# Semaphore offsets for turn, decay, state and output waits, and the move of the last layer-norm bias load to the scalar engine's queue

A Trainium2 kernel in raw Bass, reviewed for correctness before it was run.

## The reference

~~~python
import math
import jax, jax.numpy as jnp
from jax import lax
import numpy as np
D_MODEL = 1024
BATCH = 1
SEQ = 1024
DEPTH = 1
POOL_WINDOWS = (2, 4, 8, 16)
POOL_GROUPS = len(POOL_WINDOWS)
POOL_WIDTH = D_MODEL
POOL_GROUP_DIM = POOL_WIDTH // POOL_GROUPS
SSM_EXPAND = 2
SSM_INNER = SSM_EXPAND * D_MODEL
SSM_HEAD_DIM = 64
SSM_HEADS = SSM_INNER // SSM_HEAD_DIM
SSM_GROUPS = 8
SSM_HEADS_PER_GROUP = SSM_HEADS // SSM_GROUPS
SSM_STATE = 128
SSM_CONV = 4
SSM_CHUNK = 128
SSM_CONV_DIM = SSM_INNER + 2 * SSM_GROUPS * SSM_STATE
SSM_NORM_GROUP = SSM_INNER // SSM_GROUPS
N_BRANCHES = 2
SPLITS = (
    POOL_WIDTH,
    POOL_WIDTH + SSM_INNER,
    POOL_WIDTH + SSM_INNER + SSM_CONV_DIM,
    POOL_WIDTH + SSM_INNER + SSM_CONV_DIM + SSM_HEADS,
    POOL_WIDTH + SSM_INNER + SSM_CONV_DIM + SSM_HEADS + D_MODEL,
)
IN_COLS = POOL_WIDTH + SSM_INNER + SSM_CONV_DIM + SSM_HEADS + N_BRANCHES * D_MODEL
PEER_HEADS = 8
PEER_KEYS = 128
PEER_EXPERTS = PEER_KEYS * PEER_KEYS
PEER_QUERY = 256
PEER_HALF = PEER_QUERY // 2
PEER_TOPK = 16
PEER_BLOCK = 128
DN_ALPHA = (2.0 * DEPTH) ** 0.25
DN_BETA = (8.0 * DEPTH) ** -0.25
LN_EPS = 1e-5
RMS_EPS = 1e-5
kernel_name = "hybrid_pool_ssd_peer_deepnorm"
def layer_norm(x, g, b):
    xf = x.astype(jnp.float32)
    mu = jnp.mean(xf, axis=-1, keepdims=True)
    xc = xf - mu
    var = jnp.mean(xc * xc, axis=-1, keepdims=True)
    return (xc * lax.rsqrt(var + LN_EPS) * g.astype(jnp.float32) + b.astype(jnp.float32)).astype(x.dtype)
def pool_mixer(u, pool_w, pool_scale):
    b, l, _ = u.shape
    uf = u.astype(jnp.float32).reshape(b, l, POOL_GROUPS, POOL_GROUP_DIM)
    cs = jnp.cumsum(uf, axis=1)
    pos = jnp.arange(1, l + 1, dtype=jnp.float32)
    means = []
    for gi, w in enumerate(POOL_WINDOWS):
        c = cs[:, :, gi]
        lagged = jnp.pad(c, ((0, 0), (w, 0), (0, 0)))[:, :l]
        count = jnp.minimum(pos, float(w))[None, :, None]
        means.append((c - lagged) / count)
    pooled = jnp.stack(means, axis=2) - uf
    mixed = jnp.einsum('blgc,gcd->blgd', pooled, pool_w.astype(jnp.float32))
    return (mixed.reshape(b, l, POOL_WIDTH) * pool_scale.astype(jnp.float32)).astype(u.dtype)
def causal_depthwise_conv(v, w, bias):
    out = lax.conv_general_dilated(
        v, w[:, None, :], window_strides=(1,), padding=[(SSM_CONV - 1, 0)],
        dimension_numbers=('NWC', 'WIO', 'NWC'), feature_group_count=v.shape[-1])
    return out + bias
def seg_decay(acum):
    q = acum.shape[-1]
    mask = jnp.tril(jnp.ones((q, q), dtype=bool))
    diff = acum[..., :, None] - acum[..., None, :]
    return jnp.exp(jnp.where(mask, diff, -jnp.inf))
def ssd_scan(x, dt, a, bmat, cmat):
    b, l = x.shape[0], x.shape[1]
    nc = l // SSM_CHUNK
    G, R, P, N, Q = SSM_GROUPS, SSM_HEADS_PER_GROUP, SSM_HEAD_DIM, SSM_STATE, SSM_CHUNK
    xd = (x.astype(jnp.float32) * dt[..., None]).reshape(b, nc, Q, G, R, P)
    adt = (dt * a).reshape(b, nc, Q, G, R)
    acum = jnp.cumsum(adt, axis=2).transpose(0, 1, 3, 4, 2)
    bc = bmat.astype(jnp.float32).reshape(b, nc, Q, G, N)
    cc = cmat.astype(jnp.float32).reshape(b, nc, Q, G, N)
    lmat = seg_decay(acum)
    cb = jnp.einsum('bclgn,bcsgn->bcgls', cc, bc)
    y_diag = jnp.einsum('bcgls,bcgrls,bcsgrp->bclgrp', cb, lmat, xd)
    decay_states = jnp.exp(acum[..., -1:] - acum)
    states = jnp.einsum('bclgn,bcgrl,bclgrp->bcgrpn', bc, decay_states, xd)
    chunk_decay = jnp.exp(acum[..., -1])
    def step(h, inp):
        st, dc = inp
        return h * dc[..., None, None] + st, h
    h0 = jnp.zeros((b, G, R, P, N), jnp.float32)
    _, prev = lax.scan(step, h0, (jnp.moveaxis(states, 1, 0), jnp.moveaxis(chunk_decay, 1, 0)))
    prev = jnp.moveaxis(prev, 0, 1)
    y_off = jnp.einsum('bclgn,bcgrpn,bcgrl->bclgrp', cc, prev, jnp.exp(acum))
    return (y_diag + y_off).reshape(b, l, SSM_HEADS, P)
def ssm_mixer(z, xbc, dt_raw, conv_w, conv_b, dt_bias, a_log, d_skip, norm_w, out_w):
    b, l, _ = z.shape
    xbc = jax.nn.silu(causal_depthwise_conv(xbc, conv_w, conv_b))
    xs = xbc[..., :SSM_INNER].reshape(b, l, SSM_HEADS, SSM_HEAD_DIM)
    bm = xbc[..., SSM_INNER:SSM_INNER + SSM_GROUPS * SSM_STATE].reshape(b, l, SSM_GROUPS, SSM_STATE)
    cm = xbc[..., SSM_INNER + SSM_GROUPS * SSM_STATE:].reshape(b, l, SSM_GROUPS, SSM_STATE)
    dt = jax.nn.softplus(dt_raw.astype(jnp.float32) + dt_bias.astype(jnp.float32))
    a = -jnp.exp(a_log.astype(jnp.float32))
    y = ssd_scan(xs, dt, a, bm, cm)
    y = y + d_skip.astype(jnp.float32)[:, None] * xs.astype(jnp.float32)
    y = y.reshape(b, l, SSM_INNER) * jax.nn.silu(z.astype(jnp.float32))
    yg = y.reshape(b, l, SSM_GROUPS, SSM_NORM_GROUP)
    yg = yg * lax.rsqrt(jnp.mean(yg * yg, axis=-1, keepdims=True) + RMS_EPS)
    y = (yg.reshape(b, l, SSM_INNER) * norm_w.astype(jnp.float32)).astype(z.dtype)
    return y @ out_w
def peer(x, w_q, sub_keys, expert_u, expert_v):
    b, l, d = x.shape
    t = b * l
    xt = x.reshape(t, d)
    q = (xt @ w_q).reshape(t, PEER_HEADS, 2, PEER_HALF).astype(jnp.float32)
    s = jnp.einsum('thkc,knc->thkn', q, sub_keys.astype(jnp.float32))
    top_s, top_i = lax.top_k(s, PEER_TOPK)
    cand_s = top_s[:, :, 0, :, None] + top_s[:, :, 1, None, :]
    cand_i = top_i[:, :, 0, :, None] * PEER_KEYS + top_i[:, :, 1, None, :]
    best_s, best_pos = lax.top_k(cand_s.reshape(t, PEER_HEADS, PEER_TOPK * PEER_TOPK), PEER_TOPK)
    expert_idx = jnp.take_along_axis(cand_i.reshape(t, PEER_HEADS, PEER_TOPK * PEER_TOPK), best_pos, axis=-1)
    gate = jax.nn.softmax(best_s, axis=-1)
    nb = t // PEER_BLOCK
    def block(args):
        xb, ib, gb = args
        h = jnp.einsum('td,thkd->thk', xb, expert_u[ib])
        act = (jax.nn.gelu(h.astype(jnp.float32), approximate=False) * gb).astype(xb.dtype)
        return jnp.einsum('thk,thkd->td', act, expert_v[ib])
    out = lax.map(block, (xt.reshape(nb, PEER_BLOCK, d),
                          expert_idx.reshape(nb, PEER_BLOCK, PEER_HEADS, PEER_TOPK),
                          gate.reshape(nb, PEER_BLOCK, PEER_HEADS, PEER_TOPK)))
    return out.reshape(b, l, d)
def setup_inputs(seed: int = 0) -> dict:
    key = jax.random.key(seed)
    ks = jax.random.split(key, 20)
    f32 = jnp.float32
    nrm = lambda k, shape, scale: jax.random.normal(k, shape, f32) * scale
    dt0 = jnp.exp(jax.random.uniform(ks[6], (DEPTH, SSM_HEADS), f32)
                  * (math.log(0.1) - math.log(0.001)) + math.log(0.001))
    return {
        "x": nrm(ks[0], (BATCH, SEQ, D_MODEL), 1.0),
        "w_in": nrm(ks[1], (DEPTH, D_MODEL, IN_COLS), D_MODEL ** -0.5),
        "pool_w": nrm(ks[2], (DEPTH, POOL_GROUPS, POOL_GROUP_DIM, POOL_GROUP_DIM), POOL_GROUP_DIM ** -0.5),
        "pool_scale": 1.0 + nrm(ks[3], (DEPTH, POOL_WIDTH), 0.02),
        "conv_w": nrm(ks[4], (DEPTH, SSM_CONV, SSM_CONV_DIM), SSM_CONV ** -0.5),
        "conv_b": nrm(ks[5], (DEPTH, SSM_CONV_DIM), 0.02),
        "dt_bias": dt0 + jnp.log(-jnp.expm1(-dt0)),
        "a_log": jnp.log(jax.random.uniform(ks[7], (DEPTH, SSM_HEADS), f32, 1.0, 16.0)),
        "d_skip": 1.0 + nrm(ks[8], (DEPTH, SSM_HEADS), 0.02),
        "ssm_norm_w": 1.0 + nrm(ks[9], (DEPTH, SSM_INNER), 0.02),
        "ssm_out": nrm(ks[10], (DEPTH, SSM_INNER, D_MODEL), SSM_INNER ** -0.5),
        "w_out": nrm(ks[11], (DEPTH, D_MODEL, D_MODEL), D_MODEL ** -0.5 * DN_BETA),
        "ln1_g": 1.0 + nrm(ks[12], (DEPTH, D_MODEL), 0.02),
        "ln1_b": nrm(ks[13], (DEPTH, D_MODEL), 0.02),
        "w_q": nrm(ks[14], (DEPTH, D_MODEL, PEER_HEADS * PEER_QUERY), D_MODEL ** -0.5),
        "sub_keys": nrm(ks[15], (DEPTH, 2, PEER_KEYS, PEER_HALF), PEER_HALF ** -0.5),
        "expert_u": nrm(ks[16], (DEPTH, PEER_EXPERTS, D_MODEL), D_MODEL ** -0.5),
        "expert_v": nrm(ks[17], (DEPTH, PEER_EXPERTS, D_MODEL), DN_BETA),
        "ln2_g": 1.0 + nrm(ks[18], (DEPTH, D_MODEL), 0.02),
        "ln2_b": nrm(ks[19], (DEPTH, D_MODEL), 0.02),
    }
def reference(x, w_in, pool_w, pool_scale, conv_w, conv_b, dt_bias, a_log, d_skip, ssm_norm_w,
              ssm_out, w_out, ln1_g, ln1_b, w_q, sub_keys, expert_u, expert_v, ln2_g, ln2_b):
    h = x
    for i in range(DEPTH):
        proj = h @ w_in[i]
        pool_in, z, xbc, dt_raw, g_pool, g_ssm = jnp.split(proj, SPLITS, axis=-1)
        a_out = pool_mixer(pool_in, pool_w[i], pool_scale[i])
        m_out = ssm_mixer(z, xbc, dt_raw, conv_w[i], conv_b[i], dt_bias[i], a_log[i],
                          d_skip[i], ssm_norm_w[i], ssm_out[i])
        merged = jax.nn.sigmoid(g_pool) * a_out + jax.nn.sigmoid(g_ssm) * m_out
        h = layer_norm(DN_ALPHA * h + merged @ w_out[i], ln1_g[i], ln1_b[i])
        h = layer_norm(DN_ALPHA * h + peer(h, w_q[i], sub_keys[i], expert_u[i], expert_v[i]),
                       ln2_g[i], ln2_b[i])
    return h
_drawn_inputs = setup_inputs
def setup_inputs(seed=0):
    import zlib
    import numpy as np
    out = dict(_drawn_inputs(seed))
    spreads = {}
    factors = {'pool_scale': 3.237, 'd_skip': 3.517, 'ssm_norm_w': 2.791, 'ln2_g': 2.907, 'ln2_b': 2.842}
    for name, (base, spread) in spreads.items():
        noise = np.random.default_rng([zlib.crc32(name.encode()), seed]).standard_normal(out[name].shape)
        drawn = base * np.exp(spread * noise) if base else spread * noise
        out[name] = __import__('jax').numpy.asarray(drawn.astype(out[name].dtype))
    for name, factor in factors.items():
        out[name] = (out[name] * factor).astype(out[name].dtype)
    return out
~~~

## The kernel before

This version passed the check below.

Parts that the change does not touch are left out, as marked.

~~~python
from contextlib import ExitStack
import concourse.bass as bass
from concourse import mybir
ALU = mybir.AluOpType
ACT = mybir.ActivationFunctionType
AX = mybir.AxisListType
F32 = mybir.dt.float32
U32 = mybir.dt.uint32
ds = bass.ds
P = 128
SEQ = 1024
D = 1024
KD = D // P
T = 256
NT = T // P
NC = SEQ // T
WINDOWS = (2, 4, 8, 16)
HALO = 16
INNER = 2 * D
HEADS = 32
HD = 64
GROUPS = 8
HG = HEADS // GROUPS
GW = HG * HD
TAPS = 4
PH = 8
KEYS = 128
TOPK = 16
UNITS = NT * PH
NCAND = sum(TOPK // (i + 1) for i in range(TOPK))
ALPHA = 2.0 ** 0.25
EPS = 1e-5
NEG = -1e30
LOWEST = -3.4028234663852886e38
RING = 4
AJ = 4
BA, BC, BW, BD = 8 * AJ, 12, 4, 8
BLOCKS = BA + BC + BW + BD
MA, MC, MW, MD = 8, 8, 4, 8
MAINS = AJ * MA + MC + MW + MD
TA, TW, TD = 6, 4, 8
TURNS = AJ * TA + TW + TD
ROWS = 8
def build(nc, x, xt, wblocks, wdt, poolw, pscale, convw, convb, dtb, alog, dskip, normw,
          ln1g, ln1b, ln2g, ln2b, subkt, eu, ev, out):
    with ExitStack() as ctx:
        def sb(name, shape, dt=F32):
            return ctx.enter_context(nc.sbuf_tensor(name, shape, dt))
        def pb(name):
            return ctx.enter_context(nc.psum_tensor(name, [P, 512], F32))
        def sem(name):
            return ctx.enter_context(nc.semaphore(name))
# ... lines 53 to 63 left out
        lng1, lnb1 = sb("lng1", [P, D]), sb("lnb1", [P, D])
        lng2, lnb2 = sb("lng2", [P, D]), sb("lnb2", [P, D])
        cw = sb("cw", [P, AJ * 4 * 2, TAPS])
        cbias = sb("cbias", [P, AJ * 4 * 2])
# ... lines 68 to 82 left out
        BT, CT = sb("BT", [P, 2, T]), sb("CT", [P, 2, T])
# ... lines 84 to 100 left out
        NTH = NT * HEADS
# ... lines 102 to 140 left out
        const_dma = sem("const_dma")
        const_made = sem("const_made")
        dve_ready = sem("dve_ready")
        a_made = sem("a_made")
        w_ready = [sem(f"w_ready{r}") for r in range(RING)]
        block_done = sem("block_done")
        xt_ready = sem("xt_ready")
        pw_ready = sem("pw_ready")
        xres_ready = sem("xres_ready")
        main_free = sem("main_free")
        turn_ready = sem("turn_ready")
        turn_free = sem("turn_free")
        conv_raw, conv_out, conv_act = sem("conv_raw"), sem("conv_out"), sem("conv_act")
        pool_raw, pool_done = sem("pool_raw"), sem("pool_done")
        dt_proj, dt_abs, dt_exp, dt_u, dt_ln = (sem(n) for n in ("dt_proj", "dt_abs", "dt_exp", "dt_u", "dt_ln"))
        adt_ready, acum_ready, dec_in, dec_ready = (sem(n) for n in ("adt_ready", "acum_ready", "dec_in", "dec_ready"))
        adtc_ready = sem("adtc_ready")
        l_ready, lexp_ready = sem("l_ready"), sem("lexp_ready")
        cb_ready, m_done = sem("cb_ready"), sem("m_done")
        y_ready, y_free, st_ready, st_used = sem("y_ready"), sem("y_free"), sem("st_ready"), sem("st_used")
        rms_in, rms_sqrt, rms_rstd = sem("rms_in"), sem("rms_sqrt"), sem("rms_rstd")
        yn_ready = sem("yn_ready")
        pair_merged = sem("pair_merged")
        ln1_var, ln1_std, h_ready = sem("ln1_var"), sem("ln1_std"), sem("h_ready")
        topk_done = sem("topk_done")
        sm_in, sm_exp = sem("sm_in"), sem("sm_exp")
        idx_ready = sem("idx_ready")
        row_ready = [sem(f"row_ready{r}") for r in range(ROWS)]
        row_free = sem("row_free")
        gelu_ready = sem("gelu_ready")
        ln2_var, ln2_std, out_ready, out_done = (sem(n) for n in ("ln2_var", "ln2_std", "out_ready", "out_done"))
        BANKS = 2
        CONV = 2
        TURNED = 2
        NCONST = 13
        def spread(ap, n):
            s = list(ap.shape)
            return ap.unsqueeze(len(s)).to_broadcast(s + [n])
        def heads(table, t, j, gg):
            return table[:, ds(t * HEADS + j * 2 * HG + gg * HG, HG)]
        def weave(slots, front, per_slot=1):
            for _ in slots:
                for _ in range(per_slot):
                    next(front, None)
            for _ in front:
                pass
        def emptied(eng, c, m):
            eng.wait_ge(main_free, c * MAINS + m + BANKS)
        def unturned(eng, c, m):
            eng.wait_ge(turn_free, c * TURNS + m + BANKS)
        block = ctx.enter_context(nc.Block())
        @block.sync
        def _(sp):
            for dst_, src in ((wdt_s[:, :, :], wdt), (subk[:, :, :], subkt), (cw[:, :, :], convw),
                              (cbias[:, :], convb), (psc[:, :], pscale), (nw[:, :], normw),
                              (dtb_s[:, :], dtb.to_broadcast([P, HEADS])),
                              (a_s[:, :], alog.to_broadcast([P, HEADS])),
                              (dsk[:, :], dskip.to_broadcast([P, HEADS])),
                              (lng1[:, :], ln1g.to_broadcast([P, D])), (lnb1[:, :], ln1b.to_broadcast([P, D])),
                              (lng2[:, :], ln2g.to_broadcast([P, D])), (lnb2[:, :], ln2b.to_broadcast([P, D]))):
                sp.dma_start(dst_, src).then_inc(const_dma, 16)
            def load_blocks(c, b):
                for r in range(RING):
                    sp.wait_ge(block_done, c * BLOCKS + b + r + 1)
                    sp.dma_start(ring[r][:, :, :], wblocks[ds(b + r, 1), :, :].rearrange("o p (k n) -> (o p) k n", k=KD)
                                 ).then_inc(w_ready[r], 16)
            def load_xt(c):
                sp.dma_start(xT[:, :, :], xt[:, :, ds(c * T, T)]).then_inc(xt_ready, 16)
            def superchunk(c):
                with sp.Fori(0, AJ) as j:
                    load_blocks(c, j * 8)
                    sp.wait_ge(turn_ready, c * TURNS + (j - 1) * TA + 4 + TURNED)
                    sp.dma_start(pw[:, :, :], poolw[ds(j, 1), :, :, :].rearrange("o p k n -> (o p) k n")
                                 ).then_inc(pw_ready, 16)
                    load_blocks(c, j * 8 + 4)
                with sp.Fori(0, 2) as m:
                    load_blocks(c, BA + m * 4)
                sp.wait_ge(turn_ready, c * TURNS + AJ * TA + TURNED)
                sp.dma_start(xres, x[ds(c * T, T), :].rearrange("(t p) d -> p t d", p=P)).then_inc(xres_ready, 16)
                with sp.Fori(0, 4) as m:
                    load_blocks(c, BA + 8 + m * 4)
            load_xt(0)
            with sp.Fori(0, NC - 1) as c:
                superchunk(c)
                load_xt(c + 1)
            superchunk(NC - 1)
        @block.gpsimd
        def _(pool):
            pool.memset(ones[:, :], 1.0).then_inc(const_made, 1)
            pool.memset(mask[:, :, :], 0.0).then_inc(const_made, 1)
            pool.wait_ge(const_dma, 16 * NCONST)
            pool.memset(ident[:, :], 0.0).then_inc(const_made, 1)
            pool.wait_ge(const_made, 3)
# ... lines 234 to 245 left out
            pool.reg_mov(count, 1)
            with pool.Fori(0, NC * UNITS // 2) as pair:
                for b in range(2):
                    for table in (eu, ev):
                        for k in range(TOPK):
                            n = pool.snap(count)
                            if table is eu and k == 0:
                                pool.wait_ge(idx_ready, pair * 2 + b + 1)
                            pool.wait_ge(row_free, n)
                            pool.reg_add(count, count, 1)
                            pool.indirect_dma_start(rows[k % ROWS][:, :], None, table,
                                                    bass.IndirectOffsetOnAxis(ap=icur[b][:, k:k + 1], axis=0)
                                                    ).then_inc(row_ready[k % ROWS], 16)
        @block.tensor
        def _(pe):
            def block_in(c, turns, n):
                pe.wait_ge(w_ready[n % RING], (c * (BLOCKS // RING) + turns + n // RING + 1) * 16)
                return ring[n % RING]
            def bank(c, m, n):
                pe.wait_ge(main_free, c * MAINS + m + n + 1)
                return main[n % 2]
            def turn_bank(c, m, n):
                pe.wait_ge(turn_free, c * TURNS + m + n + 1)
                return turn[n % 2]
            def channels(dst_, w, src):
                for ct in range(2):
                    for k in range(KD):
                        last = pe.matmul(dst_[:, ct * T:(ct + 1) * T], w[:, k, ct * P:(ct + 1) * P], src[:, k, :],
                                         start=(k == 0), stop=(k == KD - 1))
                return last
            def tokens(dst_, w, src):
                for t in range(NT):
                    for k in range(KD):
                        last = pe.matmul(dst_[:, t * 256:(t + 1) * 256], src[:, k, t * P:(t + 1) * P], w[:, k, :],
                                         start=(k == 0), stop=(k == KD - 1))
                return last
            def dt_stage(c):
                pe.wait_ge(st_used, c * 4 * AJ)
                for t in range(NT):
                    for k in range(KD):
                        last = pe.matmul(stbank[:, 256 + t * HEADS:256 + (t + 1) * HEADS], xT[:, k, t * P:(t + 1) * P],
                                         wdt_s[:, k, :], start=(k == 0), stop=(k == KD - 1))
                last.then_inc(dt_proj, 1)
                pe.wait_ge(adt_ready, c + 1)
                pe.matmul(stbank[:, 320:320 + NTH], upper[:, :], adt[:, :], start=True, stop=True)
                pe.matmul(stbank[:, 384:384 + NTH], ones[:, :], adt[:, :], start=True, stop=True).then_inc(acum_ready, 1)
            def scan_scores(c, j, s):
                t, gg = s // 2, s % 2
                n = c * 4 * AJ + j * 4 + s
                pe.wait_ge(m_done, n + 2)
                pe.matmul(cbbank[:, 0:P], BT[:, gg, t * P:(t + 1) * P], CT[:, gg, t * P:(t + 1) * P],
                          start=True, stop=True).then_inc(cb_ready, 1)
                pe.wait_ge(lexp_ready, n)
                pe.matmul(lbank[:, :], ident[:, :], mask[:, :, :].rearrange("p h l -> p (h l)"), start=True, stop=False,
                          skip_group_check=True)
                for h in range(HG):
                    last = pe.matmul(lbank[:, h * P:(h + 1) * P],
                                     adtc[:, t, gg * HG + h:gg * HG + h + 1].to_broadcast([P, P]), upper[:, :],
                                     start=False, stop=(h == HG - 1), skip_group_check=True)
                last.then_inc(l_ready, 1)
            def scan_outputs(c, j, s):
                t, gg = s // 2, s % 2
                n = c * 4 * AJ + j * 4 + s
                pe.wait_ge(m_done, n + 3)
                pe.wait_ge(y_free, n + 1)
                if s >= 2:
                    pe.wait_ge(st_used, n - 1)
                pe.matmul(ybank[:, GW:2 * GW], CT[:, gg, t * P:(t + 1) * P],
                          state[:, ds(j * 2 * GW + gg * GW, GW)], start=True, stop=True)
                for h in range(HG):
                    last = pe.matmul(ybank[:, h * HD:(h + 1) * HD], mm[:, s % 2, h, :],
                                     xd[:, s % 2, h * HD:(h + 1) * HD], start=True, stop=True)
                last.then_inc(y_ready, 1)
                pe.wait_ge(st_used, n)
                pe.matmul(stbank[:, 0:GW], btok[:, t, gg * P:(gg + 1) * P], xdd[:, s % 2, :],
                          start=True, stop=True).then_inc(st_ready, 1)
            def front(c):
                pe.wait_ge(xt_ready, (c + 1) * 16)
                dt_stage(c)
                with pe.Fori(0, AJ) as j:
                    for n in range(8):
                        w = block_in(c, j * (8 // RING), n)
                        dst_ = bank(c, j * MA, n)
                        last = (tokens if n in (4, 5) else channels)(dst_, w, xT)
                        last.then_inc(block_done, 1)
                    conv0 = c * 4 * AJ + j * 4 + CONV
                    pe.wait_ge(conv_act, conv0 + 2)
                    for t in range(NT):
                        dst_ = turn_bank(c, j * TA, t)
                        for ct in range(4):
                            last = pe.transpose(dst_[:, ct * P:(ct + 1) * P], xs[:, ct, t * P:(t + 1) * P], ident[:, :])
                        last.then_inc(turn_ready, 1)
                    pe.wait_ge(conv_act, conv0 + 4)
                    dst_ = turn_bank(c, j * TA, 2)
                    for t in range(NT):
                        for ct in range(2):
                            last = pe.transpose(dst_[:, t * 256 + ct * P:t * 256 + (ct + 1) * P],
                                                BT[:, ct, t * P:(t + 1) * P], ident[:, :])
                    last.then_inc(turn_ready, 1)
                    pe.wait_ge(pw_ready, (c * AJ + j + 1) * 16)
                    pe.wait_ge(pool_done, c * AJ + j + 1)
                    dst_ = turn_bank(c, j * TA, 3)
                    for ct in range(2):
                        for k in range(2):
                            last = pe.matmul(dst_[:, ct * T:(ct + 1) * T], pw[:, k, ct * P:(ct + 1) * P],
                                             pooled[:, k, :], start=(k == 0), stop=(k == 1))
                    last.then_inc(turn_ready, 1)
# ... lines 353 to 392 left out
                with pe.Fori(0, 2) as i:
# ... lines 394 to 408 left out
                    for hh in range(4):
                        if hh < 3:
                            query(hh + 1)
                        score(hh)
            pe.sem_inc(block_done, RING)
            pe.sem_inc(turn_ready, TURNED)
            pe.wait_ge(const_dma, 16 * NCONST)
            pe.wait_ge(const_made, 11)
            pe.wait_ge(dve_ready, 1)
            with pe.Fori(0, NC) as c:
                front(c)
        @block.scalar
        def _(act):
# ... lines 422 to 424 left out
            def turned(c, m, n):
                act.wait_ge(turn_ready, c * TURNS + m + n + 1 + TURNED)
                return turn[n % 2]
            def silu_conv(c, j, n):
# ... lines 429 to 480 left out
            def decays(c, j, s):
# ... lines 482 to 485 left out
                for h in range(HG):
                    last = act.activation(lexp[:, s % 2, h, :], lbank[:, h * P:(h + 1) * P], ACT.Exp,
                                          bias=nacum[:, ds(t * HEADS + j * 2 * HG + gg * HG + h, 1)])
                last.then_inc(lexp_ready, 1)
            def front_a4(c, j):
                for s in range(4):
# ... lines 492 to 546 left out
            def finish_tile(c, t):
                act.wait_ge(ln2_var, c * NT + t + 1)
                act.activation(pstd[:, :], pstd[:, :], ACT.Sqrt).then_inc(ln2_std, 1)
                act.wait_ge(out_ready, c * NT + t + 1)
                act.dma_start(out[ds(c * T + t * P, P), :], acc[:, :]).then_inc(out_done, 16)
            def superchunk(cf, cp):
                if cf is not None:
# ... lines 554 to 557 left out
                    if cp is not None:
                        gelu(cp, j * 2, 0)
                    if cf is not None:
                        front_a2(cf, j)
                        front_a3(cf, j)
                    if cp is not None:
                        gelu(cp, j * 2 + 1, 1)
                    if cf is not None:
                        front_a4(cf, j)
                if cp is not None:
                    finish_tile(cp, 0)
                for i in range(2):
                    if cf is not None:
                        front_pair(cf, 2 * i)
                    if cp is not None:
                        gelu(cp, 8 + i, i)
                    if cf is not None:
                        front_pair(cf, 2 * i + 1)
                if cf is not None:
                    front_w(cf)
                if cp is not None:
                    gelu(cp, 10, 0)
                    gelu(cp, 11, 1)
                with act.Fori(0, 2) as i:
                    for b in range(2):
                        if cf is not None:
                            front_d(cf, i, 2 * b)
                        if cp is not None:
                            gelu(cp, 12 + i * 2 + b, b)
                        if cf is not None:
                            front_d(cf, i, 2 * b + 1)
                if cp is not None:
                    finish_tile(cp, 1)
            act.sem_inc(main_free, BANKS)
            act.sem_inc(turn_free, BANKS)
            act.sem_inc(conv_act, CONV)
            act.wait_ge(const_dma, 16 * NCONST)
            act.activation(a_s[:, :], a_s[:, :], ACT.Exp).then_inc(a_made, 1)
            act.wait_ge(dve_ready, 1)
            superchunk(0, None)
            with act.Fori(0, NC - 1) as c:
                superchunk(c + 1, c)
            superchunk(None, NC - 1)
            act.wait_ge(out_done, 16 * NC * NT)
        @block.vector
        def _(dve):
            def front_dt(c):
                dve.wait_ge(dt_proj, c + 1)
                dve.tensor_tensor(dtv[:, :].rearrange("p (t h) -> p t h", t=NT),
                                  stbank[:, 256:256 + NTH].rearrange("p (t h) -> p t h", t=NT),
                                  dtb_s[:, :].unsqueeze(1).to_broadcast([P, NT, HEADS]), ALU.add)
                dve.drain()
                dve.tensor_scalar(dtu[:, :], dtv[:, :], -1.0, None, ALU.mult)
                dve.drain()
                dve.tensor_tensor(dte[:, :], dtv[:, :], dtu[:, :], ALU.min).then_inc(dt_abs, 1)
                dve.wait_ge(dt_exp, c + 1)
                dve.tensor_scalar(dtu[:, :], dte[:, :], 1.0, None, ALU.add).then_inc(dt_u, 1)
                dve.drain()
                dve.tensor_scalar(dt_[:, :], dtu[:, :], -1.0, None, ALU.add)
                dve.reciprocal(adt[:, :], dtu[:, :])
                dve.drain()
                dve.tensor_tensor(dte[:, :], dte[:, :], dt_[:, :], ALU.subtract)
                dve.drain()
                dve.tensor_tensor(dte[:, :], dte[:, :], adt[:, :], ALU.mult)
                dve.drain()
                dve.wait_ge(dt_ln, c + 1)
                dve.tensor_tensor(dtl[:, :], dtl[:, :], dte[:, :], ALU.add)
                dve.drain()
                dve.scalar_tensor_tensor(out=dt_[:, :], in0=dtv[:, :], scalar=0.0, in1=dtl[:, :],
                                         op0=ALU.max, op1=ALU.add)
                dve.drain()
                dve.tensor_tensor(adt[:, :].rearrange("p (t h) -> p t h", t=NT),
                                  dt_[:, :].rearrange("p (t h) -> p t h", t=NT),
                                  a_s[:, :].unsqueeze(1).to_broadcast([P, NT, HEADS]), ALU.mult).then_inc(adt_ready, 1)
                dve.wait_ge(acum_ready, c + 1)
                dve.tensor_scalar(nacum[:, :], stbank[:, 320:320 + NTH], -1.0, None, ALU.mult)
                dve.drain()
# ... lines 635 to 656 left out
            def pooling(c, j, first):
                dve.wait_ge(pool_raw, c * AJ + j + 1)
                E = HALO + T
                src, dst_, reach = praw, psa, 1
                for w in range(4):
# ... lines 662 to 665 left out
                    if first:
                        fixed = yt1[:, 0:32].rearrange("p (a t) -> p a t", a=2)
                        dve.tensor_tensor(fixed, dst_[:, :, HALO:HALO + 16],
                                          pfix[:, w, :].unsqueeze(1).to_broadcast([P, 2, 16]), ALU.mult)
                        dve.drain()
                        spans = ((fixed, slice(0, 16)), (dst_[:, :, HALO + 16:E], slice(16, T)))
                    else:
                        spans = ((fixed, slice(0, T)),)
                    coef = pcoef[:, ds(j, 1), w:w + 1].rearrange("p a b -> p (a b)")
                    for s, to in spans:
                        o = pooled[:, :, to]
                        if w == 0:
                            raw = praw[:, :, HALO + to.start:HALO + to.stop]
                            last = dve.scalar_tensor_tensor(out=o, in0=s, scalar=coef, in1=raw,
                                                            op0=ALU.mult, op1=ALU.subtract)
                        else:
                            last = dve.scalar_tensor_tensor(out=o, in0=s, scalar=coef, in1=o,
                                                            op0=ALU.mult, op1=ALU.add)
                    if w == 3:
                        last.then_inc(pool_done, 1)
                    dve.drain()
                    src, dst_, reach = dst_, (psb if dst_ is psa else psa), 2 * reach
                    yield
            def merge_pool(c, j):
                unturned(dve, c, j * TA + 4)
                dve.tensor_tensor(merged[:, ds(j * 2, 2), :], asb, gps, ALU.mult)
                yield
            def scan_pre(c, j, s):
                t, gg = s // 2, s % 2
                n = c * 4 * AJ + j * 4 + s
                xv = xtok[:, t, gg * GW:(gg + 1) * GW].rearrange("p (h d) -> p h d", h=HG)
                dve.tensor_tensor(xd[:, s % 2, :].rearrange("p (h d) -> p h d", h=HG), xv,
                                  spread(heads(dt_, t, j, gg), HD), ALU.mult)
                dve.tensor_tensor(xdd[:, s % 2, :].rearrange("p (h d) -> p h d", h=HG), xv,
                                  spread(heads(dst, t, j, gg), HD), ALU.mult)
                yield
                dve.wait_ge(cb_ready, n + 1)
                dve.wait_ge(lexp_ready, n + 1)
                dve.tensor_tensor(mm[:, s % 2, :, :], lexp[:, s % 2, :, :],
                                  cbbank[:, 0:P].unsqueeze(1).to_broadcast([P, HG, P]), ALU.mult).then_inc(m_done, 1)
                yield
            def scan_post(c, j, s):
                t, gg = s // 2, s % 2
                n = c * 4 * AJ + j * 4 + s
                xv = xtok[:, t, gg * GW:(gg + 1) * GW].rearrange("p (h d) -> p h d", h=HG)
                y3 = yt1[:, :].rearrange("p (h d) -> p h d", h=HG)
                dve.drain()
                dve.tensor_tensor(yt2[:, :].rearrange("p (h d) -> p h d", h=HG), xv,
                                  spread(dsk[:, ds(j * 2 * HG + gg * HG, HG)], HD), ALU.mult)
                st = state[:, ds(j * 2 * GW + gg * GW, GW)]
                dve.wait_ge(y_ready, n + 1)
                dve.tensor_tensor(y3, ybank[:, GW:2 * GW].rearrange("p (h d) -> p h d", h=HG),
                                  spread(heads(eacum, t, j, gg), HD), ALU.mult)
                dve.tensor_tensor(st.rearrange("p (h d) -> p h d", h=HG), st.rearrange("p (h d) -> p h d", h=HG),
                                  spread(heads(cdec, t, j, gg), HD), ALU.mult)
                dve.drain()
                dve.tensor_tensor(yt1[:, :], yt1[:, :], ybank[:, 0:GW], ALU.add).then_inc(y_free, 1)
                dve.wait_ge(st_ready, n + 1)
                dve.tensor_tensor(st, st, stbank[:, 0:GW], ALU.add).then_inc(st_used, 1)
                yield
                dve.drain()
                dve.tensor_tensor(yt1[:, :], yt1[:, :], yt2[:, :], ALU.add)
                dve.drain()
                y = yg[:, t, gg * GW:(gg + 1) * GW]
                dve.tensor_tensor(y, yt1[:, :], zs[:, t, gg * GW:(gg + 1) * GW], ALU.mult)
                dve.drain()
                dve.tensor_tensor_reduce(yt2[:, :], y, y, 1.0, 0.0, ALU.mult, ALU.add, rms[:, s:s + 1])
                yield
            def rms_scale(c, j):
                dve.drain()
                dve.tensor_scalar(rms[:, :], rms[:, :], 1.0 / GW, EPS, ALU.mult, ALU.add).then_inc(rms_in, 1)
# ... lines 737 to 817 left out
            def candidates():
# ... lines 819 to 823 left out
                for src, dst_ in ((tm, cand), (tf, candi)):
                    at = 0
                    for a in range(5):
                        n = TOPK // (a + 1)
                        dve.tensor_tensor(dst_[:, :, at:at + n], src[:, :, 1, 0:n],
                                          src[:, :, 0, a:a + 1].to_broadcast([P, 8, n]), ALU.add)
                        at += n
                    for a in range(5, 8):
                        dve.tensor_tensor(dst_[:, :, at:at + 2], src[:, :, 1, 0:2],
                                          src[:, :, 0, a:a + 1].to_broadcast([P, 8, 2]), ALU.add)
                        at += 2
                    dve.tensor_tensor(dst_[:, :, at:at + 8], src[:, :, 0, 8:16],
                                      src[:, :, 1, 0:1].to_broadcast([P, 8, 8]), ALU.add)
                    yield
                dve.drain()
# ... lines 839 to 851 left out
                dve.tensor_copy(posf, pos[:, :, :])
                dve.tensor_tensor(bex, bm, bm[:, :, 0:1].to_broadcast([P, 8, TOPK]), ALU.subtract).then_inc(sm_in, 1)
                dve.drain()
                yield
            def choose(c, i):
                for u in range(8):
                    dve.tensor_tensor(sel1, iota[:, :].unsqueeze(1).to_broadcast([P, TOPK, NCAND]),
                                      spread(posf[:, u, :], NCAND), ALU.is_equal)
                    dve.drain()
                    dve.tensor_tensor(sel1, sel1, candi[:, u, :].unsqueeze(1).to_broadcast([P, TOPK, NCAND]), ALU.mult)
                    dve.drain()
                    yield
# ... lines 864 to 877 left out
                yield
            def front_d(c, i, quarter):
                if quarter < 2:
                    yield from side_topk(c, i, 2 * quarter)
                    yield from side_topk(c, i, 2 * quarter + 1)
                elif quarter == 2:
                    yield from candidates()
                else:
                    yield from choose(c, i)
            def take_over():
                dve.tensor_copy(idxp[:, 0:UNITS, :], idxf[:, :, :])
                dve.tensor_copy(gatep[:, :, :], gatef[:, :, :])
                dve.tensor_copy(hp[:, :, :], hf[:, :, :])
                dve.drain()
            def next_indices(u, b):
                dve.tensor_copy(icur[b][:, :].unsqueeze(1), idxp[:, ds(u, 1), :]).then_inc(idx_ready, 1)
            def dots(c, t, u, b):
                for k in range(TOPK):
                    dve.wait_ge(row_ready[k % ROWS], (c * UNITS * 4 + u * 4 + k // ROWS + 1) * 16)
                    r = rows[k % ROWS][:, :]
                    last = dve.tensor_tensor_reduce(r, r, hp[:, t, :], 1.0, 0.0, ALU.mult, ALU.add, hdot[:, b, k:k + 1])
                    last.then_inc(row_free, 1)
                    yield
            def sums(c, u, b):
                dve.wait_ge(gelu_ready, c * UNITS + u + 1)
                dve.tensor_tensor(hact[:, b:b + 1, :], hgel[:, b:b + 1, :], gatep[:, ds(u, 1), :], ALU.mult)
                for k in range(TOPK):
                    dve.drain()
                    dve.wait_ge(row_ready[k % ROWS], (c * UNITS * 4 + u * 4 + 2 + k // ROWS + 1) * 16)
                    dve.scalar_tensor_tensor(out=acc[:, :], in0=rows[k % ROWS][:, :], scalar=hact[:, b, k:k + 1],
                                             in1=acc[:, :], op0=ALU.mult, op1=ALU.add).then_inc(row_free, 1)
                    yield
            def start_tile(c, t):
                dve.wait_ge(out_done, (c * NT + t) * 16)
                dve.tensor_scalar(acc[:, :], hp[:, t, :], ALPHA, None, ALU.mult)
            def finish_tile(c, t):
                dve.drain()
                for a in range(2):
                    dve.bn_stats(pstats[:, a, :], acc[:, a * 512:(a + 1) * 512])
                dve.drain()
                dve.bn_aggr(pmv[:, :], pstats[:, :, :])
                dve.drain()
                dve.tensor_scalar(pstd[:, :], pmv[:, 1:2], EPS, None, ALU.add).then_inc(ln2_var, 1)
                dve.wait_ge(ln2_std, c * NT + t + 1)
                dve.reciprocal(prst[:, :], pstd[:, :])
                dve.drain()
                dve.tensor_scalar(acc[:, :], acc[:, :], pmv[:, 0:1], prst[:, :], ALU.subtract, ALU.mult)
                dve.drain()
                dve.tensor_tensor(acc[:, :], acc[:, :], lng2[:, :], ALU.mult)
                dve.drain()
                dve.tensor_tensor(acc[:, :], acc[:, :], lnb2[:, :], ALU.add).then_inc(out_ready, 1)
            def none():
                return iter(())
            def superchunk(cf, cp, first=False):
                f, e = cf is not None, cp is not None
                if e:
                    take_over()
                if f:
                    front_dt(cf)
                if e:
                    start_tile(cp, 0)
                with dve.Fori(0, AJ) as j:
                    for b in range(2):
                        a, z = ((front_a1(cf, j), front_a2(cf, j, first)) if b == 0
                                else (front_a3(cf, j), front_a4(cf, j))) if f else (none(), none())
                        if e:
                            next_indices(j * 2 + b + 1, 1 - b)
                        weave(dots(cp, 0, j * 2 + b, b) if e else none(), a)
                        weave(sums(cp, j * 2 + b, b) if e else none(), z, 2 if b else 1)
                if e:
                    finish_tile(cp, 0)
                for i in range(2):
                    if e:
                        next_indices(9 + i, 1 - i)
                    weave(dots(cp, 1, 8 + i, i) if e else none(), front_pair(cf, 2 * i) if f else none())
                    if e and i == 0:
                        start_tile(cp, 1)
                    weave(sums(cp, 8 + i, i) if e else none(), front_pair(cf, 2 * i + 1) if f else none())
                if e:
                    next_indices(11, 1)
                weave(dots(cp, 1, 10, 0) if e else none(), front_w(cf) if f else none())
                if e:
                    weave(sums(cp, 10, 0), none())
                    next_indices(12, 0)
                    weave(dots(cp, 1, 11, 1), none())
                    weave(sums(cp, 11, 1), none())
                with dve.Fori(0, 2) as i:
                    if e:
                        dve.tensor_copy(idxp[:, UNITS, :], idxf[:, 0, :])
                        dve.drain()
                    for b in range(2):
                        if e:
                            next_indices(13 + i * 2 + b, 1 - b)
                        weave(dots(cp, 1, 12 + i * 2 + b, b) if e else none(), front_d(cf, i, 2 * b) if f else none())
                        weave(sums(cp, 12 + i * 2 + b, b) if e else none(), front_d(cf, i, 2 * b + 1) if f else none())
                if e:
                    finish_tile(cp, 1)
            dve.sem_inc(conv_out, CONV)
            dve.sem_inc(m_done, 2)
            dve.sem_inc(y_free, 1)
            dve.sem_inc(topk_done, 2)
            dve.sem_inc(row_free, ROWS)
            dve.memset(pcoef[:, :, :], 0.0)
            dve.memset(ctail[:, :, :], 0.0)
            dve.memset(ptail[:, :, :], 0.0)
            dve.memset(state[:, :], 0.0)
            dve.drain()
            for w in range(4):
                dve.memset(pcoef[:, w, w:w + 1], 1.0 / WINDOWS[w])
            dve.wait_ge(const_made, 11)
            for w in range(4):
                dve.tensor_scalar(pfix[:, w, :], pfix[:, w, :], float(WINDOWS[w]), None, ALU.min)
            dve.drain()
            dve.reciprocal(pfix[:, :, :], pfix[:, :, :])
            dve.drain()
            for w in range(4):
                dve.tensor_scalar(pfix[:, w, :], pfix[:, w, :], float(WINDOWS[w]), None, ALU.mult)
            dve.wait_ge(const_dma, 16 * NCONST)
            dve.wait_ge(a_made, 1)
            dve.tensor_scalar(a_s[:, :], a_s[:, :], -1.0, None, ALU.mult).then_inc(dve_ready, 1)
            dve.drain()
            superchunk(0, None, first=True)
            dve.tensor_copy(icur[0][:, :], idxf[:, 0, :]).then_inc(idx_ready, 1)
            with dve.Fori(0, NC - 1) as c:
                superchunk(c + 1, c)
            superchunk(None, NC - 1)
_OUT = (1, SEQ, D)
def kernel(**inputs):
    import numpy as np
    import concourse.bacc as bacc
    from concourse.bass_utils import run_bass_kernel_spmd
    a = {k: np.asarray(v) for k, v in inputs.items()}
    w_in = a["w_in"][0]
    at = {"pool": 0, "z": D, "x": D + INNER, "B": D + 2 * INNER, "C": D + 2 * INNER + D,
# ... lines 1012 to 1032 left out
    arrays = {
# ... lines 1034 to 1042 left out
        "normw": a["ssm_norm_w"][0].reshape(INNER // P, P).T,
        "ln1g": a["ln1_g"], "ln1b": a["ln1_b"], "ln2g": a["ln2_g"], "ln2b": a["ln2_b"],
        "subkt": a["sub_keys"][0].transpose(2, 0, 1),
        "eu": a["expert_u"][0], "ev": a["expert_v"][0],
# ... lines 1047 to 1049 left out
    args = [nc.dram_tensor(k, v.shape, mybir.dt.from_np(v.dtype), kind="ExternalInput").ap() for k, v in arrays.items()]
    args.append(nc.dram_tensor("h_out", (SEQ, D), F32, kind="ExternalOutput").ap())
# ... lines 1052 to 1055 left out
~~~

## The change

The change gives the semaphores whose first wait was against zero a starting credit, or a larger one, so that no wait in the scan, the turn banks or the output tiles is against zero. `TURNED` grows to 3, and `LEXP` and `STATE` are added as credits on `lexp_ready` and `st_used`. For `out_done`, the credit is a real transfer: the load of `lnb2` moves from the constant list on the sync queue to the scalar queue and counts as the first 16. The constant count falls to 12 to match.

~~~diff
--- before.py
+++ after.py
@@ -170,10 +170,11 @@
         gelu_ready = sem("gelu_ready")
         ln2_var, ln2_std, out_ready, out_done = (sem(n) for n in ("ln2_var", "ln2_std", "out_ready", "out_done"))
         BANKS = 2
         CONV = 2
-        TURNED = 2
-        NCONST = 13
+        TURNED = 3
+        LEXP = STATE = 1
+        NCONST = 12
         def spread(ap, n):
             s = list(ap.shape)
             return ap.unsqueeze(len(s)).to_broadcast(s + [n])
         def heads(table, t, j, gg):
@@ -196,9 +197,9 @@
                               (dtb_s[:, :], dtb.to_broadcast([P, HEADS])),
                               (a_s[:, :], alog.to_broadcast([P, HEADS])),
                               (dsk[:, :], dskip.to_broadcast([P, HEADS])),
                               (lng1[:, :], ln1g.to_broadcast([P, D])), (lnb1[:, :], ln1b.to_broadcast([P, D])),
-                              (lng2[:, :], ln2g.to_broadcast([P, D])), (lnb2[:, :], ln2b.to_broadcast([P, D]))):
+                              (lng2[:, :], ln2g.to_broadcast([P, D]))):
                 sp.dma_start(dst_, src).then_inc(const_dma, 16)
             def load_blocks(c, b):
                 for r in range(RING):
                     sp.wait_ge(block_done, c * BLOCKS + b + r + 1)
@@ -279,9 +280,9 @@
                         last = pe.matmul(dst_[:, t * 256:(t + 1) * 256], src[:, k, t * P:(t + 1) * P], w[:, k, :],
                                          start=(k == 0), stop=(k == KD - 1))
                 return last
             def dt_stage(c):
-                pe.wait_ge(st_used, c * 4 * AJ)
+                pe.wait_ge(st_used, c * 4 * AJ + STATE)
                 for t in range(NT):
                     for k in range(KD):
                         last = pe.matmul(stbank[:, 256 + t * HEADS:256 + (t + 1) * HEADS], xT[:, k, t * P:(t + 1) * P],
                                          wdt_s[:, k, :], start=(k == 0), stop=(k == KD - 1))
@@ -294,9 +295,9 @@
                 n = c * 4 * AJ + j * 4 + s
                 pe.wait_ge(m_done, n + 2)
                 pe.matmul(cbbank[:, 0:P], BT[:, gg, t * P:(t + 1) * P], CT[:, gg, t * P:(t + 1) * P],
                           start=True, stop=True).then_inc(cb_ready, 1)
-                pe.wait_ge(lexp_ready, n)
+                pe.wait_ge(lexp_ready, n + LEXP)
                 pe.matmul(lbank[:, :], ident[:, :], mask[:, :, :].rearrange("p h l -> p (h l)"), start=True, stop=False,
                           skip_group_check=True)
                 for h in range(HG):
                     last = pe.matmul(lbank[:, h * P:(h + 1) * P],
@@ -308,16 +309,16 @@
                 n = c * 4 * AJ + j * 4 + s
                 pe.wait_ge(m_done, n + 3)
                 pe.wait_ge(y_free, n + 1)
                 if s >= 2:
-                    pe.wait_ge(st_used, n - 1)
+                    pe.wait_ge(st_used, n - 1 + STATE)
                 pe.matmul(ybank[:, GW:2 * GW], CT[:, gg, t * P:(t + 1) * P],
                           state[:, ds(j * 2 * GW + gg * GW, GW)], start=True, stop=True)
                 for h in range(HG):
                     last = pe.matmul(ybank[:, h * HD:(h + 1) * HD], mm[:, s % 2, h, :],
                                      xd[:, s % 2, h * HD:(h + 1) * HD], start=True, stop=True)
                 last.then_inc(y_ready, 1)
-                pe.wait_ge(st_used, n)
+                pe.wait_ge(st_used, n + STATE)
                 pe.matmul(stbank[:, 0:GW], btok[:, t, gg * P:(gg + 1) * P], xdd[:, s % 2, :],
                           start=True, stop=True).then_inc(st_ready, 1)
             def front(c):
                 pe.wait_ge(xt_ready, (c + 1) * 16)
@@ -587,19 +588,21 @@
                         if cf is not None:
                             front_d(cf, i, 2 * b + 1)
                 if cp is not None:
                     finish_tile(cp, 1)
+            act.dma_start(lnb2[:, :], ln2b.to_broadcast([P, D])).then_inc(out_done, 16)
             act.sem_inc(main_free, BANKS)
             act.sem_inc(turn_free, BANKS)
+            act.sem_inc(lexp_ready, LEXP)
             act.sem_inc(conv_act, CONV)
             act.wait_ge(const_dma, 16 * NCONST)
             act.activation(a_s[:, :], a_s[:, :], ACT.Exp).then_inc(a_made, 1)
             act.wait_ge(dve_ready, 1)
             superchunk(0, None)
             with act.Fori(0, NC - 1) as c:
                 superchunk(c + 1, c)
             superchunk(None, NC - 1)
-            act.wait_ge(out_done, 16 * NC * NT)
+            act.wait_ge(out_done, 16 * (NC * NT + 1))
         @block.vector
         def _(dve):
             def front_dt(c):
                 dve.wait_ge(dt_proj, c + 1)
@@ -699,9 +702,9 @@
                 dve.tensor_tensor(xdd[:, s % 2, :].rearrange("p (h d) -> p h d", h=HG), xv,
                                   spread(heads(dst, t, j, gg), HD), ALU.mult)
                 yield
                 dve.wait_ge(cb_ready, n + 1)
-                dve.wait_ge(lexp_ready, n + 1)
+                dve.wait_ge(lexp_ready, n + 1 + LEXP)
                 dve.tensor_tensor(mm[:, s % 2, :, :], lexp[:, s % 2, :, :],
                                   cbbank[:, 0:P].unsqueeze(1).to_broadcast([P, HG, P]), ALU.mult).then_inc(m_done, 1)
                 yield
             def scan_post(c, j, s):
@@ -907,9 +910,9 @@
                     dve.scalar_tensor_tensor(out=acc[:, :], in0=rows[k % ROWS][:, :], scalar=hact[:, b, k:k + 1],
                                              in1=acc[:, :], op0=ALU.mult, op1=ALU.add).then_inc(row_free, 1)
                     yield
             def start_tile(c, t):
-                dve.wait_ge(out_done, (c * NT + t) * 16)
+                dve.wait_ge(out_done, (c * NT + t + 1) * 16)
                 dve.tensor_scalar(acc[:, :], hp[:, t, :], ALPHA, None, ALU.mult)
             def finish_tile(c, t):
                 dve.drain()
                 for a in range(2):
@@ -974,8 +977,9 @@
                     finish_tile(cp, 1)
             dve.sem_inc(conv_out, CONV)
             dve.sem_inc(m_done, 2)
             dve.sem_inc(y_free, 1)
+            dve.sem_inc(st_used, STATE)
             dve.sem_inc(topk_done, 2)
             dve.sem_inc(row_free, ROWS)
             dve.memset(pcoef[:, :, :], 0.0)
             dve.memset(ctail[:, :, :], 0.0)
~~~

## The check

The check is the build for the chip, then a run in the instruction-level simulator with its race detector on. The run must end, and the outputs must be finite and agree with the reference within bounds. The ways it can end:

A. it passes
B. a data race: two accesses to the same memory (SBUF, PSUM or DRAM) that nothing orders, a PSUM bank conflict among them
C. a semaphore race: a wait that different increments can meet, or an increment or clear that is not ordered with a wait and can change what the wait sees
D. deadlock or hang: instructions wait on each other for ever, whether the build finds the cycle, the simulator stops, or the run times out
E. NaN or inf turns up in an output or on the way
F. wrong values: finite, but they differ from the reference by more than the check allows
G. a read of memory that was never written or still holds another tile's data, or an access out of bounds
H. the build refuses the kernel: no space, an operand or instruction that the hardware rules do not allow, or a check of the builder such as low-precision accumulation
I. the chip stops the program with an error

## The review, before the run

**`out_done` and `lnb2` (least trust).**
- The semaphore now counts two kinds of DMA, both issued by the scalar engine. The Trainium skill's "DMA: Bandwidth & Descriptors" warns that two DMAs in flight on one semaphore can together meet a wait before either has landed.
- The first output store waits for `out_ready` 1, which the vector engine raises in `finish_tile(0, 0)`. That follows `start_tile(0, 0)`, which waits `(c * NT + t + 1) * 16` = 16. The `lnb2` load has therefore landed before any store is issued, and only that load can meet 16.
- For tile i, `start_tile` needs i stores plus the load, 16(i+1), before it overwrites `acc`. That is the value written, so the reuse of `acc` under a store stays protected.
- The only visible reader of `lnb2` is the vector `finish_tile`, which follows a `start_tile` in program order. Losing the `const_dma` cover does no harm. The opening `superchunk(0, None, first=True)` never reaches `finish_tile`.
- The final wait is `16 * (NC * NT + 1)` = 144: eight stores and one load.

**`const_dma`.**
- The sync list now holds `wdt_s`, `subk`, `cw`, `cbias`, `psc`, `nw`, `dtb_s`, `a_s`, `dsk`, `lng1`, `lnb1` and `lng2`. These are 12, and `NCONST = 12`. All four waiting engines use the name, so none waits for a thirteenth.

**`lexp_ready`.**
- It gets 1 from `act.sem_inc(lexp_ready, LEXP)`, then 1 per `decays`.
- The tensor engine waits `n + LEXP` before rewriting `lbank`, so n earlier decays have read it.
- The vector engine waits `n + 1 + LEXP` before reading `lexp` for step n. At n = 0 the values are 1 and 2, and the credit alone cannot meet 2.
- The credit comes before any scalar wait, so it cannot be held up.

**`st_used`.**
- It gets 1 from `dve.sem_inc(st_used, STATE)`, then one per `scan_post`, 16 per superchunk.
- `dt_stage` waits 1, 17, 33 and 49, so all earlier `stbank` reads are over.
- `scan_outputs` at s >= 2 waits `n - 1 + STATE`, that is n - 1 real updates. Those include step n - 2, which shares this state slice.
- `n + STATE` before the `stbank` matmul covers the previous `scan_post` read of that bank.
- The early credit does not expose the `state` memset, because the tensor engine still waits `dve_ready` 1, which comes after it.

**`turn_ready`.**
- The tensor engine adds `TURNED` = 3 at its start.
- The sync wait before loading `pw` is `c * TURNS + (j - 1) * TA + 4 + TURNED`. At c = 0, j = 0 this is -6 + 4 + 3 = 1, met by the credit. At j = 1 it is 7, so four real turns, and the fourth is the matmul that reads `pw`.
- At c = 1, j = 0 it is 37, or 34 real turns. The tensor engine reaches that without the new `pw`, so there is no cycle.
- The scalar `turned` and the `xres` wait use the same name. `turn_free` keeps `BANKS` and is untouched.

**Deadlock.** Each new minimum of 1 or 16 is met by an instruction that precedes every wait on its engine. On the tensor engine, both `sem_inc` calls come before the `const_dma` wait.

**Semaphore order.** Each credit sits on the engine that makes the later increments, ahead of them in program order. This is the pattern `conv_act` and `m_done` already used. `out_done` starts at zero for its first DMA, and its waits are multiples of 16.

**Build, shapes and numerics.** No tensor, bank or semaphore is added. The `lnb2` copy keeps its shape and broadcast source, and the scalar queue already issued plain DMAs. No arithmetic changes.

**Remaining doubt.** A wait in the omitted lines might use a literal instead of a named offset. The visible `turn_ready` waits all use the name, and every visible wait on `st_used` and `lexp_ready` was changed.

Chances: A 93%, B 2%, C 2%, D 1.5%, E 0.2%, F 0.5%, G 0.3%, H 0.4%, I 0.1%.

Forecast: A

## The result

The version passed the check.

## Which parts matter

Each of these was run through the same check:

- the change without its part at lines 298 to 312 (from `pe.wait_ge(lexp_ready, n)`) of the kernel before: passed the check
- the change without its part at lines 319 to 593 (from `pe.wait_ge(st_used, n)`) of the kernel before: deadlocked ("DeadlockException: Deadlock detected! / simulate(): machine quiescent with 26 timeline(s) still parked — deadlock: /   core 0 I-1283: parked on DeviceAcquire { device: Engine { engine: PE, component: WAIT_STAGE }, role: OTHER, parts: DeviceParts { mask: 65535, mode: 0 } }")
- the change without its part at lines 601 to 703 (from `act.wait_ge(out_done, 16 * NC * NT)`) of the kernel before: failed with a data race ("RaceCondition: Single-core race (core 0) / WRITE(lexp) without proper synchronization with prior op READ(lexp) which is DVE instruction #86, but this WRITE is only synchronized with DVE instructions through #83. / Prior Instruction I-3536 : DVE TensorTensor wait:S[lexp_ready]>=R[DVE_tmp_3163] out=[dt.float32@mm_set:[[1024, 128], [1, 512]]] in=[dt.float32@lexp_set:[[1024, 128], [1, 512]], dt.float32@cbbank_set:[[512, 128], [0, 4], [1, 128]]] op=AluOpType.mult  update:S[m_done]++1")

## Why

**The decay table `lexp`.** The scalar engine's `decays` writes it and raises `lexp_ready`. The vector engine reads it in `scan_pre` behind `dve.wait_ge(lexp_ready, n + 1 + LEXP)`. With one credit, the wait at step 0 is for 2, so the credit alone cannot meet it.

The run without the part at lines 601 to 703 decides this. Against the credit, the old `n + 1` proves only n decays. It failed with "WRITE(lexp) without proper synchronization with prior op READ(lexp)". The read named there is a `DVE TensorTensor` that waits on `lexp_ready` and updates `m_done`, which is the `mm` product. That part also holds the final `out_done` wait, but the error names `lexp`, so it tests only the wait in `scan_pre`.

**The credit itself.** On the tensor engine, `pe.wait_ge(lexp_ready, n + LEXP)` stands before the `lbank` matmuls, which raise `l_ready`. On the scalar engine the `lbank` reads in `decays` come before `lexp_ready` is raised. Without `act.sem_inc(lexp_ready, LEXP)`, the wait at n = 0 is for 1, and the first increment needs the matmuls behind that wait.

The run without the part at lines 319 to 593 lacks this credit, and it deadlocked. It also lacks the `lnb2` load. Without that load, `start_tile(0, 0)` would wait for 16 on `out_done`, while the first store needs the `out_ready` that follows it. The `lexp_ready` wait comes first, in the opening `superchunk(0, None)`. The tool names the tensor engine's wait stage but not the semaphore.

**Two tensor-engine waits another wait already covers.** The run without the part at lines 298 to 312 kept the old `n` on `lexp_ready` and `n - 1` on `st_used`, each one real increment short. It passed, and the code shows why.
- `scan_scores` first waits `m_done` at `n + 2`. With two credits that is n real products. The last of them waited for decay n - 1, which has therefore read `lbank`.
- `scan_outputs` waits `y_free` at `n + 1`. With one credit that is n real increments, the last from `scan_post` of step n - 1. The `state` update of step n - 2 comes earlier on the vector engine, with a `dve.drain()` between.

**`stbank`.** `pe.wait_ge(st_used, n + STATE)` asks for n real updates before the bank is rewritten. `y_free` does not cover this, since `scan_post` raises it before it reads `stbank`. No run tests this line alone, because its removal came together with the missing credit and load.

**`out_done` and `lnb2`.** The load is the first increment of 16. `start_tile` waits `(c * NT + t + 1) * 16`, so before tile i it needs the load and i stores. The first store follows `out_ready` 1, which follows the wait for 16, so the load is never in flight together with a store. Keeping the old `(c * NT + t) * 16` would let `acc` be overwritten one store early; this was not run. Reverting only the final wait would leave 128 of 144 required; this was not run either.

**Counts.** The constant list has 12 loads and `NCONST = 12`. With `TURNED = 3`, sync's first `pw` wait is -6 + 4 + 3 = 1 and its second is 7, that is four real turns, the fourth being the matmul that reads `pw`.

The deadlock message alone does not say which of the two missing increments stopped the run; the code order points to the `lexp_ready` credit. No run shows whether the `stbank` wait is needed.

## On a chip

The pass does not show DMA completion on real hardware, where by the Trainium skill's "DMA: Bandwidth & Descriptors" two transfers in flight on one semaphore can fill each other's count. The code keeps the `lnb2` load and the first store apart through `start_tile` and `out_ready`, so no trouble from this sharing is expected, but no chip run is shown.

## The review in hindsight

The forecast was right. The deciding step was to check each credit against its wait with numbers, above all "At n = 0 the values are 1 and 2, and the credit alone cannot meet 2." The run that put that wait back raced on `lexp`.

The trace of the shared `out_done` semaphore was also sound: it showed that the load must land before the first store can be issued.

One point was left unsaid, though what the review states there is true. The review credits the tensor engine's `n + LEXP` and `n - 1 + STATE` waits with protecting `lbank` and the `state` slice. The run with both one short passed, because `pe.wait_ge(m_done, n + 2)` and `pe.wait_ge(y_free, n + 1)` already order those accesses. Following those two chains would have told which of the new offsets carry weight.

## What to carry to other kernels

When a semaphore gets a starting credit, find every wait on it and raise each by the credit. A consumer's wait left at the old count can let it read one step early, which the run here showed as a race on `lexp`; waits raised without the credit can leave the first trip waiting on itself. Before calling a wait essential, follow the other waits of that engine, since a second semaphore may already prove the same order. If a load joins a semaphore that counts stores, check that a wait separates the two.
